# Two transformer blocks: dilated attention, GQA, bidirectional RWKV and expert-lookup MLPs

A Trainium2 kernel in Tile, and a series of changes to it. Each change is traced through the code, then its result is given.

The kernel holds 256 tokens as 16 feature tiles of 128 partitions. Each weight block is loaded by DMA and split into a high and a low F32R half by ScalarE and VectorE. `product` then multiplies it on TensorE in three terms per K-step into one `psA` buffer. Most split activations live in the 64-slot ring `hl`; scratch PSUM comes from the pools `psS`, `psQ`, `psR` and `psS2`, opened one after another beside `psA`, where every tag of a pool takes `bufs` banks. The phases are attention with gating and convolution, a squared-ReLU MLP, grouped attention, a chunked two-direction RWKV recurrence, and a product-key expert layer. No semaphore is written by hand: dependencies tracked per tile order the engines, and a tile takes a slot at its first write and returns it after its last access.

## The inputs

The reference program's inputs, by name, type and shape:

~~~text
x: float32 [1, 256, 2048]
attn_norm: float32 [1, 2048]
w_in: float32 [1, 2048, 5632]
sgu_w: float32 [1, 8, 128, 128]
sgu_b: float32 [1, 8, 128]
conv_w: float32 [1, 3, 768]
q_norm: float32 [1, 64]
k_norm: float32 [1, 64]
w_out: float32 [1, 2048, 2048]
mlp_norm: float32 [1, 2048]
w_mlp_in: float32 [1, 2048, 8192]
w_mlp_out: float32 [1, 8192, 2048]
w_in_2: float32 [1, 2048, 5248]
mu_prev_2: float32 [1, 3712]
mu_next_2: float32 [1, 3712]
w0_2: float32 [1, 2, 1024]
w2_2: float32 [1, 2, 96, 1024]
a0_2: float32 [1, 2, 1024]
a2_2: float32 [1, 2, 96, 1024]
g2_2: float32 [1, 256, 1024]
k_k_2: float32 [1, 1024]
k_a_2: float32 [1, 1024]
r_k_2: float32 [1, 16, 64]
lnx_w_2: float32 [1, 1024]
lnx_b_2: float32 [1, 1024]
q_norm_w_2: float32 [1, 64]
k_norm_w_2: float32 [1, 64]
w_out_2: float32 [1, 2048, 2048]
norm1_w_2: float32 [1, 2048]
norm2_w_2: float32 [1, 2048]
w_pq_2: float32 [1, 2048, 2048]
sub_keys_2: float32 [1, 8, 2, 128, 128]
u_tab_2: float32 [1, 16384, 2048]
v_tab_2: float32 [1, 16384, 2048]
normf_w_2: float32 [2048]
~~~

## The kernel

This version passes the check below.

~~~python
import math
import numpy as np
import concourse.bass as bass
from concourse import mybir
F32 = mybir.dt.float32
F32R = mybir.dt.float32r
F16 = mybir.dt.float16
U32 = mybir.dt.uint32
AF = mybir.ActivationFunctionType
ALU = mybir.AluOpType
AX = mybir.AxisListType
PSUM = bass.MemoryType.PSUM
ADD, SUB, MUL = ALU.add, ALU.subtract, ALU.mult
P = 128
T = 256
EPS = 1e-6
GN_EPS = 64e-5
DECAY = math.exp(-0.5)
NA = 56
NS = 16
_VEC = [
    ("attn_norm", 16), ("mlp_norm", 16), ("norm1", 16), ("norm2", 16), ("normf", 16),
    ("conv_w", 18), ("qn1", 1), ("kn1", 1), ("qn2", 1), ("kn2", 1),
    ("mu_prev", 29), ("mu_next", 29), ("a0", 16), ("k_k", 8), ("k_a", 8), ("r_k", 8),
    ("lnx_w", 8), ("lnx_b", 8),
]
VOFF = {}
_o = 0
for _n, _w in _VEC:
    VOFF[_n] = _o
    _o += _w
NVEC = _o
ORD1 = []
for _i in (0, 2, 4, 1, 3, 5):
    ORD1 += [("q", _i, 26 + _i), ("k", _i, 32 + _i), ("v", _i, 38 + _i)]
for _i in range(4):
    ORD1 += [("au", _i, _i), ("av", _i, 4 + _i)]
for _i in range(6):
    ORD1 += [("c", _i, 14 + _i), ("x", _i, 20 + _i), ("b", _i, 8 + _i)]
KORD1 = list(range(10, 16)) + list(range(0, 10))
ORD2 = [("gk", 0, 37), ("gk", 1, 38), ("gv", 0, 39), ("gv", 1, 40)]
ORD2 += [("gq", _i, 29 + _i) for _i in range(8)]
ORD2 += [("lo", _i, 24 + _i) for _i in range(3)] + [("gl", _i, 27 + _i) for _i in range(2)]
for _i in range(8):
    ORD2 += [("rk", _i, 8 + _i), ("rr", _i, _i), ("rv", _i, 16 + _i)]
def _consts():
    f = np.float32
    i = np.arange(P)
    same = (i[:, None] // 64 == i[None] // 64)
    c = {}
    c["ident"] = np.eye(P, dtype=f)
    c["blk1"] = same.astype(f)
    c["ones"] = np.ones((P, P), f)
    c["iota"] = np.broadcast_to(i.astype(f), (P, P))
    c["tril"] = (i[:, None] <= i[None]).astype(f)
    t = np.arange(T)
    for g, (w, d) in enumerate(((128, 1), (512, 4), (2048, 16))):
        q, s = t[:, None], t[None]
        ok = (s <= q) & (s >= q - w) & ((q - s) % d == 0)
        m = np.where(ok, 0.0, -1e30).astype(f)
        c[f"dil{g}"] = np.concatenate([m[:P, :P], m[P:]], 1)
    inv = (10000.0 ** (-np.arange(0, 32, 2, dtype=f) / f(32))).astype(f)
    rows = (t // 64).astype(f)
    cols = (t % 64).astype(f)
    cos = np.zeros((P, T), f)
    sin = np.zeros((P, T), f)
    rot = np.zeros((P, P), f)
    for p in range(P):
        n = p % 64
        pos = rows if n < 32 else cols
        a = (pos * inv[n % 16]).astype(f)
        cos[p], sin[p] = np.cos(a), np.sin(a)
        if n % 32 < 16:
            rot[p + 16, p] = -1.0
        else:
            rot[p - 16, p] = 1.0
    c["cos"], c["sin"], c["rot"] = cos, sin, rot
    sw = np.zeros((P, P), f)
    sw[(i + 64) % P, i] = 1.0
    c["swap"] = sw
    ck = same
    c["trif"] = (ck & (i[:, None] <= i[None])).astype(f)
    c["trib"] = (ck & (i[:, None] >= i[None])).astype(f)
    s64, t64 = (i % 64)[:, None], np.arange(64)[None]
    c["ptm"] = np.concatenate([s64 < t64, s64 <= t64, s64 > t64, s64 >= t64], 1).astype(f)
    id2 = (s64 == t64).astype(f)
    c["id2"] = id2
    lv = []
    for b in (1, 2, 4, 8, 16, 32):
        pair = (s64 // (2 * b) == t64 // (2 * b))
        lo = pair & ((s64 // b) % 2 == 1) & ((t64 // b) % 2 == 0)
        up = pair & ((s64 // b) % 2 == 0) & ((t64 // b) % 2 == 1)
        lv.append(np.concatenate([lo, up], 1))
    c["lvl"] = np.concatenate(lv, 1).astype(f)
    c["lvl1t"] = np.concatenate([lv[0][:, 64:], lv[0][:, :64]], 1).astype(f)
    return c
C_G = ["ident", "blk1", "ones"]
C_1 = ["tril", "dil0", "dil1", "dil2"]
C_Q = ["rot", "swap", "cos", "sin"]
C_R = ["trif", "trib", "ptm", "id2", "lvl", "lvl1t"]
C_P = ["iota"]
def _pack(names, c):
    return np.ascontiguousarray(np.concatenate([c[n] for n in names], 1))
def _offs(names, c):
    off, o = {}, 0
    for n in names:
        off[n] = (o, c[n].shape[1])
        o += c[n].shape[1]
    return off, o
def pack_inputs(inp):
    A = {k: np.asarray(v) for k, v in inp.items()}
    asc = np.ascontiguousarray
    r = {}
    def cols(v):
        return v.reshape(-1, P).T
    def dup(v):
        return np.concatenate([v.reshape(64, 1), v.reshape(64, 1)], 0)
    def blocks(w, order=None):
        kk, n = w.shape
        b = w.reshape(kk // P, P, n // P, P).transpose(2, 1, 0, 3)
        return b if order is None else b[order]
    r["xT"] = asc(A["x"][0].T.reshape(16, P, T).transpose(1, 0, 2))
    parts = {
        "attn_norm": cols(A["attn_norm"][0]), "mlp_norm": cols(A["mlp_norm"][0]),
        "norm1": cols(A["norm1_w_2"][0]), "norm2": cols(A["norm2_w_2"][0]),
        "normf": cols(A["normf_w_2"]), "conv_w": cols(A["conv_w"][0]),
        "qn1": dup(A["q_norm"][0]), "kn1": dup(A["k_norm"][0]),
        "qn2": dup(A["q_norm_w_2"][0]), "kn2": dup(A["k_norm_w_2"][0]),
        "mu_prev": cols(A["mu_prev_2"][0]), "mu_next": cols(A["mu_next_2"][0]),
        "a0": cols(A["a0_2"][0]), "k_k": cols(A["k_k_2"][0]), "k_a": cols(A["k_a_2"][0]),
        "r_k": cols(A["r_k_2"][0]), "lnx_w": cols(A["lnx_w_2"][0]), "lnx_b": cols(A["lnx_b_2"][0]),
    }
    r["vec"] = asc(np.concatenate([parts[n] for n, _ in _VEC], 1))
    r["w1"] = asc(blocks(A["w_in"][0], [o[2] for o in ORD1]))
    wo = A["w_out"][0].reshape(16, P, 2048)[KORD1].reshape(2048, 2048)
    r["wo1"] = asc(blocks(wo))
    r["wm1"] = asc(blocks(A["w_mlp_in"][0]))
    r["wm2"] = asc(A["w_mlp_out"][0].reshape(4, 16, P, 16, P).transpose(0, 3, 2, 1, 4))
    r["w2"] = asc(blocks(A["w_in_2"][0], [o[2] for o in ORD2]))
    r["wo2"] = asc(blocks(A["w_out_2"][0]).reshape(16, P, 2, 8, P).transpose(2, 0, 1, 3, 4))
    r["wpq"] = asc(blocks(A["w_pq_2"][0]))
    r["ut"] = asc(A["u_tab_2"][0].reshape(P, P, 16, P).transpose(0, 3, 2, 1))
    r["vt"] = asc(A["v_tab_2"][0].reshape(16, 8, P, 8, 2, P).transpose(0, 3, 2, 4, 1, 5))
    r["sgw"] = asc(A["sgu_w"][0].transpose(2, 0, 1))
    r["sgb"] = asc(A["sgu_b"][0])
    r["skT"] = asc(A["sub_keys_2"][0].reshape(16, P, P).transpose(2, 0, 1))
    lora = np.zeros((8, P, 10, P), np.float32)
    w2, a2, g2 = A["w2_2"][0], A["a2_2"][0], A["g2_2"][0]
    def put(slot, r0, src):
        lora[:, r0:r0 + src.shape[0], slot, :] = src.reshape(src.shape[0], 8, P).transpose(1, 0, 2)
    put(0, 0, w2[0])
    put(1, 96, w2[1][:32])
    put(2, 0, w2[1][32:])
    put(3, 64, a2[0][:64])
    put(4, 0, a2[0][64:])
    put(5, 32, a2[1])
    put(6, 0, g2[:P])
    put(7, 0, g2[P:])
    put(8, 0, np.broadcast_to(A["w0_2"][0][0], (P, 1024)))
    put(9, 0, np.broadcast_to(A["w0_2"][0][1], (P, 1024)))
    r["lora"] = lora
    c = _consts()
    for n, names in (("cg", C_G), ("c1", C_1), ("cq", C_Q), ("cr", C_R), ("cp", C_P)):
        r[n] = _pack(names, c)
    return r
def unpack_output(o):
    return np.ascontiguousarray(o.transpose(1, 0, 2).reshape(2048, T).T).reshape(1, T, 2048)
def mega(tc, a, out, tap=lambda *x: None, stop=None):
    nc = tc.nc
    V, S, G, TE = nc.vector, nc.scalar, nc.gpsimd, nc.tensor
    cs = _consts()
    counter = [0]
    def nm(s):
        counter[0] += 1
        return f"{s}_{counter[0]}"
    def tt(o, x, y, op, eng=V):
        eng.tensor_tensor(o, x, y, op=op)
    pools = []
    def openp(name, side="left", **kw):
        pools.append(tc.alloc_tile_pool(name=name, side=side, **kw))
        return pools[-1]
    def closep(*ps_):
        for q in ps_ or pools[::-1]:
            pools.remove(q)
            q.release()
    cp = openp("const", bufs=1)
    stream = openp("stream", bufs=2)
    hl = openp("hl", bufs=64)
    nrm = openp("nrm", bufs=1)
    xp = openp("xres", side="right", bufs=1)
    psA = openp("psA", bufs=2, space=PSUM)
    psS = openp("psS", bufs=2, space=PSUM)
    vec = cp.tile([P, NVEC], F32, name="vec")
    x = [xp.tile([P, T], F32, name=f"x{j}") for j in range(16)]
    for j in range(16):
        nc.sync.dma_start(x[j], a["xT"][:, j])
    nc.sync.dma_start(vec, a["vec"])
    def load_consts(pool, names, src):
        off, n = _offs(names, cs)
        t = pool.tile([P, n], F32, name=nm(src))
        nc.sync.dma_start(t, a[src])
        return {k: t[:, o:o + w] for k, (o, w) in off.items()}
    cg = load_consts(cp, C_G, "cg")
    ident, blk1, ones = cg["ident"], cg["blk1"], cg["ones"]
    epsv = cp.tile([P, 3], F32, name="epsv")
    V.memset(epsv[:, 0:1], EPS)
    V.memset(epsv[:, 1:2], GN_EPS)
    V.memset(epsv[:, 2:3], 0.0)
    eps, gneps = epsv[:, 0:1], epsv[:, 1:2]
    cur = {"x": x, "ps": (psS, "norm")}
    def vcol(name, i=0):
        return vec[:, VOFF[name] + i:VOFF[name] + i + 1]
    def ps(shape=(P, 512)):
        pool, tag = cur["ps"]
        return pool.tile(list(shape), F32, name=nm("ps"), tag=tag)
    def ps_tag(tag, pool=psS):
        cur["ps"] = (pool, tag)
    def slot(dt=F32):
        return hl.tile([P, T], dt, name=nm("sl"), tag="hl")
    def stage(w_ap, nk):
        raw = stream.tile([P, 16, P], F32, name=nm("raw"), tag="raw", bufs=3)
        nc.sync.dma_start(raw[:, :nk], w_ap)
        res = []
        for h in range(nk // 8):
            H = stream.tile([P, 8, P], F32R, name=nm("wH"), tag="wH")
            L = stream.tile([P, 8, P], F32R, name=nm("wL"), tag="wL")
            rr = raw[:, 8 * h:8 * h + 8]
            S.copy(H, rr)
            tt(L, rr, H, SUB)
            res.append((H, L))
        return res
    def product(halves, xs):
        acc = psA.tile([P, T], F32, name=nm("acc"), tag="acc")
        n = 8 * len(halves)
        for k in range(n):
            H, L = halves[k // 8]
            xH, xL = xs[k]
            TE.matmul(acc, H[:, k % 8], xH, start=k == 0, stop=False)
            TE.matmul(acc, H[:, k % 8], xL, start=False, stop=False)
            TE.matmul(acc, L[:, k % 8], xH, start=False, stop=k == n - 1)
        return acc
    def block(w_ap, xs):
        return product(stage(w_ap, len(xs)), xs)
    def split(src, alloc=slot):
        H, L = alloc(F32R), alloc(F32R)
        S.copy(H, src)
        tt(L, src, H, SUB)
        return H, L
    def rsqrt(pool, src, scale, bias, least=None, tiles=None):
        v, r, q = tiles or (pool.tile([P, T], F32, name=nm("rs"), tag=f"rs{k}", bufs=1) for k in range(3))
        if least is None:
            S.activation(v, src, AF.Identity, bias=bias, scale=scale)
        else:
            V.tensor_scalar(v, src, least, None, op0=ALU.max)
        S.activation(r, v, AF.Ln)
        S.activation(r, r, AF.Exp, scale=-0.5)
        S.activation(q, r, AF.Square)
        tt(q, q, v, MUL)
        V.tensor_scalar(q, q, -0.5, 1.5, op0=MUL, op1=ADD)
        return r, q
    class Norm:
        def __init__(self, pool, gname):
            self.pool, self.g, self.xs, self.acc = pool, gname, [], None
        def add(self, j, scaled=True):
            x = cur["x"]
            sq = self.pool.tile([P, T], F32, name=nm("sq"), tag="nsq", bufs=1)
            if self.acc is None:
                self.acc = self.pool.tile([P, T], F32, name=nm("ssq"), tag="ssq", bufs=1)
                S.activation(self.acc, x[j], AF.Square)
            else:
                S.activation(sq, x[j], AF.Square)
                tt(self.acc, self.acc, sq, ADD)
            if scaled:
                g = vcol(self.g, j)
                H, L = slot(F32R), slot(F32R)
                S.activation(H, x[j], AF.Copy, scale=g)
                V.scalar_tensor_tensor(L, x[j], g, H, op0=MUL, op1=SUB)
                self.xs.append((H, L))
        def rstd(self):
            s = ps()
            TE.matmul(s[:, :T], ones, self.acc, start=True, stop=True)
            r, q = rsqrt(self.pool, s[:, :T], 1.0 / 2048, eps)
            y = self.pool.tile([P, T], F32, name=nm("rstd"), tag="rstd", bufs=2)
            tt(y, r, q, MUL)
            return y
    def head_norm(pool, src, g, tag):
        sq = pool.tile([P, T], F32, name=nm("hsq"), tag="hsq", bufs=2)
        S.activation(sq, src, AF.Square)
        s = ps()
        TE.matmul(s[:, :T], blk1, sq, start=True, stop=True)
        r, q = rsqrt(pool, s[:, :T], 1.0 / 64, eps)
        V.scalar_tensor_tensor(src, src, g, r, op0=MUL, op1=MUL)
        tt(src, src, q, MUL)
    S.preload_act_table_set("natural_log_exp_and_others")
    p1 = openp("p1", bufs=1)
    c1 = load_consts(p1, C_1, "c1")
    n1 = Norm(nrm, "attn_norm")
    for j in range(16):
        n1.add(j)
    rstd = n1.rstd()
    wsT = p1.tile([P, 8, P], F32, name="wsT")
    nc.sync.dma_start(wsT, a["sgw"])
    tt(wsT, wsT, c1["tril"].unsqueeze(1).to_broadcast([P, 8, P]), MUL)
    sgb = p1.tile([P, 4, P], F32, name="sgb")
    for h in range(8):
        b0 = 64 * (h % 2)
        nc.sync.dma_start(sgb[b0:b0 + 64, h // 2], a["sgb"][h:h + 1, :].to_broadcast([64, P]))
    y1 = [None] * 16
    st_mx = p1.tile([P, 2, 3, 4], F32, name="st_mx")
    st_den = p1.tile([P, 2, 3, 4], F32, name="st_den")
    qn, kn, vtok, Es, us, zc = {}, {}, {}, {}, {}, {}
    def attn_scores(i):
        g, jp = i // 2, i % 2
        ps_tag("att")
        for h in range(2):
            s = ps()
            b = slice(64 * h, 64 * h + 64)
            TE.matmul(s[:, :P], qn[i][b, :P], kn[i][b, :P], start=True, stop=True)
            TE.matmul(s[:, P:3 * P], qn[i][b, P:], kn[i][b, :], start=True, stop=True)
            e = p1.tile([P, 3 * P], F32, name=nm("E"), tag="E", bufs=8)
            V.scalar_tensor_tensor(e, s[:, :3 * P], 0.125, c1[f"dil{g}"], op0=MUL, op1=ADD)
            for t_, sl in enumerate((slice(0, P), slice(P, 3 * P))):
                k = 2 * h + t_
                mx = st_mx[:, jp, g, k:k + 1]
                V.tensor_reduce(mx, e[:, sl], axis=AX.X, op=ALU.max)
                nmx = p1.tile([P, 1], F32, name=nm("nmx"), tag="nmx", bufs=4)
                V.tensor_scalar(nmx, mx, -1.0, None, op0=MUL)
                S.activation(e[:, sl], e[:, sl], AF.Exp, bias=nmx, accum_out=st_den[:, jp, g, k:k + 1])
            Es[i, h] = e
        ps_tag("norm")
    def attn_out(jp):
        lse = p1.tile([P, 3, 4], F32, name=nm("lse"), tag="lse", bufs=2)
        mm = p1.tile([P, 4], F32, name=nm("mm"), tag="mm", bufs=2)
        S.activation(lse, st_den[:, jp], AF.Ln)
        tt(lse, lse, st_mx[:, jp], ADD)
        V.tensor_reduce(mm, lse.rearrange("p g c -> p c g"), axis=AX.X, op=ALU.max)
        tt(lse, lse, mm.unsqueeze(1).to_broadcast([P, 3, 4]), SUB)
        S.activation(lse, lse, AF.Exp)
        V.tensor_reduce(mm, lse.rearrange("p g c -> p c g"), axis=AX.X, op=ADD)
        dd = p1.tile([P, 3, 4], F32, name=nm("dd"), tag="dd", bufs=2)
        tt(dd, st_den[:, jp], mm.unsqueeze(1).to_broadcast([P, 3, 4]), MUL)
        V.reciprocal(dd, dd)
        tt(dd, dd, lse, MUL)
        for g in range(3):
            i = 2 * g + jp
            ps_tag("out")
            o = ps()
            ps_tag("att")
            for h in range(2):
                pt = ps()
                e = Es[i, h]
                for t_, sl in enumerate((slice(0, P), slice(P, 3 * P))):
                    V.tensor_scalar(e[:, sl], e[:, sl], dd[:, g, 2 * h + t_:2 * h + t_ + 1], None, op0=MUL)
                for n in range(3):
                    TE.transpose(pt[:, n * P:n * P + P], e[:, n * P:n * P + P], ident)
                pts = p1.tile([P, 3 * P], F32, name=nm("pts"), tag="pts", bufs=2)
                S.copy(pts, pt[:, :3 * P])
                b = slice(64 * h, 64 * h + 64)
                TE.matmul(o[b, :T], vtok[i][:, 0, b], pts[:, :T], start=True, stop=False)
                TE.matmul(o[b, P:T], vtok[i][:, 1, b], pts[:, T:], start=False, stop=True)
            y1[KORD1.index(10 + i)] = split(o[:, :T])
        ps_tag("norm")
    def to_tok(pool, src, tag, bufs):
        s = ps([P, 2, P])
        for t_ in range(2):
            TE.transpose(s[:, t_], src[:, t_ * P:t_ * P + P], ident)
        d = pool.tile([P, 2, P], F32, name=nm(tag), tag=tag, bufs=bufs)
        S.copy(d, s)
        return d
    for bi, (kind, i, _) in enumerate(ORD1):
        acc = block(a["w1"][bi], n1.xs)
        if kind in "qk":
            d = p1.tile([P, T], F32, name=nm("qk"), tag="a" + kind, bufs=2)
            tt(d, acc, rstd, MUL)
            head_norm(p1, d, vcol(kind + "n1"), kind)
            (qn if kind == "q" else kn)[i] = d
        elif kind == "v":
            d = p1.tile([P, T], F32, name=nm("v"), tag="av", bufs=2)
            tt(d, acc, rstd, MUL)
            vtok[i] = to_tok(p1, d, "vtok", 4)
            attn_scores(i)
            if i in (4, 5):
                attn_out(i % 2)
        elif kind == "au":
            us[i] = p1.tile([P, T], F32, name=nm("us"), tag="us", bufs=2)
            tt(us[i], acc, rstd, MUL)
        elif kind == "av":
            d = p1.tile([P, T], F32, name=nm("v"), tag="av", bufs=2)
            tt(d, acc, rstd, MUL)
            vt = to_tok(p1, d, "vtok", 4)
            ps_tag("att")
            m = ps([P, 2, P])
            ps_tag("norm")
            for h in range(2):
                b = slice(64 * h, 64 * h + 64)
                for c in range(2):
                    TE.matmul(m[b, c], vt[:, c, b], wsT[:, 2 * i + h], start=True, stop=True)
            d = p1.tile([P, T], F32, name=nm("ya"), tag="ya", bufs=2)
            d3 = d.rearrange("p (c i) -> p c i", c=2)
            tt(d3, m, sgb[:, i].unsqueeze(1).to_broadcast([P, 2, P]), ADD)
            tt(d, d, us[i], MUL)
            y1[KORD1.index(i)] = split(d)
        elif kind == "c":
            zc[i] = p1.tile([P, T], F32, name=nm("c"), tag="cc", bufs=2)
            tt(zc[i], acc, rstd, MUL)
        elif kind == "x":
            z = p1.tile([P, T + 2], F32, name=nm("z"), tag="zc", bufs=2)
            V.memset(z[:, 0:2], 0.0)
            tt(z[:, 2:], acc, rstd, MUL)
            tt(z[:, 2:], z[:, 2:], zc[i], MUL)
            zc[i] = z
        else:
            z = zc[i]
            d = p1.tile([P, T], F32, name=nm("yb"), tag="yb", bufs=2)
            V.tensor_scalar(d, z[:, 2:], vcol("conv_w", 12 + i), None, op0=MUL)
            V.scalar_tensor_tensor(d, z[:, 1:T + 1], vcol("conv_w", 6 + i), d, op0=MUL, op1=ADD)
            V.scalar_tensor_tensor(d, z[:, 0:T], vcol("conv_w", i), d, op0=MUL, op1=ADD)
            b = p1.tile([P, T], F32, name=nm("bs"), tag="bs", bufs=2)
            tt(b, acc, rstd, MUL)
            tt(d, d, b, MUL)
            y1[KORD1.index(4 + i)] = split(d)
    if stop == "y1":
        for k in range(16):
            tap(f"y1_{KORD1[k]}", y1[k][0])
        return closep()
    n2 = Norm(nrm, "mlp_norm")
    for j in range(16):
        acc = block(a["wo1"][j], y1)
        tt(x[j], x[j], acc, ADD)
        n2.add(j)
    rstd = n2.rstd()
    closep(p1)
    for j in range(16):
        tap(f"x1_{j}", x[j])
    pm = openp("pm", bufs=2)
    n3 = Norm(nrm, "norm1")
    xd = tc.dram_tile([16, P, T], F32, name="xmid")
    for q in range(4):
        hid = []
        for j in range(16):
            acc = block(a["wm1"][16 * q + j], n2.xs)
            d = pm.tile([P, T], F32, name=nm("hd"), tag="hd")
            V.scalar_tensor_tensor(d, acc, 0.0, rstd, op0=ALU.max, op1=MUL)
            S.activation(d, d, AF.Square)
            hid.append(split(d))
        for j in range(16):
            acc = block(a["wm2"][q, j], hid)
            tt(x[j], x[j], acc, ADD)
            if q == 3:
                n3.add(j)
                nc.sync.dma_start(xd[j], x[j])
    rstd = n3.rstd()
    for j in range(16):
        tap(f"x2_{j}", x[j])
    closep(pm, xp)
    if stop == "x2":
        return closep()
    closep(psS)
    psQ = openp("psQ", bufs=2, space=PSUM)
    def ps_tag(tag, pool=psQ):
        cur["ps"] = (pool, tag)
    pq = openp("pq", bufs=1)
    cq = load_consts(pq, C_Q, "cq")
    y2 = [None] * 16
    kr, vk = {}, {}
    def rope(d, tag, bufs):
        s = ps()
        TE.matmul(s[:, :T], cq["rot"], d, start=True, stop=True)
        u = pq.tile([P, T], F32, name=nm("ru"), tag="ru", bufs=2)
        tt(u, s[:, :T], cq["sin"], MUL)
        o = pq.tile([P, T], F32, name=nm(tag), tag=tag, bufs=bufs)
        tt(o, d, cq["cos"], MUL)
        tt(o, o, u, ADD)
        return o
    def gqa(i, qr):
        kv = i // 2
        ps_tag("out")
        o = ps()
        for h in range(2):
            ps_tag("att")
            s = ps([P, 2, T])
            b = slice(64 * h, 64 * h + 64)
            for t_ in range(2):
                TE.matmul(s[:, t_], qr[b, t_ * P:t_ * P + P], kr[kv, h][b, :], start=True, stop=True)
            mx = pq.tile([P, 2], F32, name=nm("gmx"), tag="gmx", bufs=2)
            V.tensor_reduce(mx, s, axis=AX.X, op=ALU.max)
            V.tensor_scalar(mx, mx, -0.125, None, op0=MUL)
            den = pq.tile([P, 2], F32, name=nm("gden"), tag="gden", bufs=2)
            e = pq.tile([P, 2, T], F32, name=nm("gE"), tag="gE", bufs=3)
            for t_ in range(2):
                S.activation(e[:, t_], s[:, t_], AF.Exp, bias=mx[:, t_:t_ + 1], scale=0.125,
                             accum_out=den[:, t_:t_ + 1])
            V.reciprocal(den, den)
            pt = ps([P, 2, T])
            for t_ in range(2):
                V.tensor_scalar(e[:, t_], e[:, t_], den[:, t_:t_ + 1], None, op0=MUL)
                for s_ in range(2):
                    TE.transpose(pt[:, s_, t_ * P:t_ * P + P], e[:, t_, s_ * P:s_ * P + P], ident)
            pts = pq.tile([P, 2, T], F32, name=nm("gpt"), tag="gpt", bufs=2)
            S.copy(pts, pt)
            vb = slice(64 * (kv % 2), 64 * (kv % 2) + 64)
            for s_ in range(2):
                TE.matmul(o[b, :T], vk[kv // 2][:, s_, vb], pts[:, s_], start=s_ == 0, stop=s_ == 1)
        y2[8 + i] = slot()
        ps_tag("norm")
        S.copy(y2[8 + i], o[:, :T])
    nblk = 0
    ps_tag("norm")
    for kind, i, _ in ORD2[:12]:
        acc = block(a["w2"][nblk], n3.xs)
        nblk += 1
        d = pq.tile([P, T], F32, name=nm("gd"), tag="gd", bufs=3)
        tt(d, acc, rstd, MUL)
        if kind == "gv":
            vk[i] = to_tok(pq, d, "gvt", 2)
            continue
        head_norm(pq, d, vcol("kn2" if kind == "gk" else "qn2"), kind)
        if kind == "gk":
            k = rope(d, "gkr", 2)
            s = ps()
            TE.matmul(s[:, :T], cq["swap"], k, start=True, stop=True)
            k2 = pq.tile([P, T], F32, name=nm("gks"), tag="gks", bufs=2)
            S.copy(k2, s[:, :T])
            kr[2 * i, 0], kr[2 * i, 1] = k, k2
            kr[2 * i + 1, 0], kr[2 * i + 1, 1] = k2, k
        else:
            gqa(i, rope(d, "gqr", 2))
    closep(pq)
    closep(psQ)
    psR = openp("psR", bufs=2, space=PSUM)
    def ps_tag(tag, pool=psR):
        cur["ps"] = (pool, tag)
    ps_tag("prep")
    pr = openp("pr", bufs=1)
    cr = load_consts(pr, C_R, "cr")
    ptm = cr["ptm"].rearrange("p (d k t) -> p d k t", d=2, k=2)
    lvl = cr["lvl"].rearrange("p (b d t) -> p b d t", b=6, d=2)
    lvl1t = cr["lvl1t"].rearrange("p (d t) -> p d t", d=2)
    id2 = cr["id2"]
    omka = pr.tile([P, 8], F32, name="omka")
    V.tensor_scalar(omka, vec[:, VOFF["k_a"]:VOFF["k_a"] + 8], -1.0, 1.0, op0=MUL, op1=ADD)
    muc = pr.tile([P, 29], F32, name="muc")
    tt(muc, vec[:, VOFF["mu_prev"]:VOFF["mu_prev"] + 29], vec[:, VOFF["mu_next"]:VOFF["mu_next"] + 29], ADD)
    V.tensor_scalar(muc, muc, -1.0, 1.0, op0=MUL, op1=ADD)
    rk2 = pr.tile([P, 8], F32, name="rk2")
    V.tensor_scalar(rk2, vec[:, VOFF["r_k"]:VOFF["r_k"] + 8], 0.5, None, op0=MUL)
    id16 = pr.tile([P, 64], F16, name="id16")
    V.tensor_copy(id16, id2)
    y2[:8] = [slot() for _ in range(8)]
    scr = {n: slot() for n in ("kk", "bon0", "bon1", "gat0", "gat1", "Y0", "Y1", "aa0", "aa1", "kd",
                               "ra", "rb", "rc", "sa", "sb", "sc")}
    def shifted(acc, ci, dst):
        z = pr.tile([P, T + 2], F32, name=nm("zp"), tag="zp", bufs=2)
        V.memset(z[:, 0:1], 0.0)
        V.memset(z[:, T + 1:T + 2], 0.0)
        tt(z[:, 1:T + 1], acc, rstd, MUL)
        S.activation(dst, z[:, 1:T + 1], AF.Copy, scale=muc[:, ci:ci + 1])
        V.scalar_tensor_tensor(dst, z[:, 0:T], vcol("mu_prev", ci), dst, op0=MUL, op1=ADD)
        V.scalar_tensor_tensor(dst, z[:, 2:T + 2], vcol("mu_next", ci), dst, op0=MUL, op1=ADD)
    lo, gl = [], []
    for kind, i, ci in ORD2[12:17]:
        acc = block(a["w2"][nblk], n3.xs)
        nblk += 1
        d = pr.tile([P, T], F32, name=nm("lo"))
        shifted(acc, ci, d)
        if kind == "lo":
            if i == 0:
                S.activation(d, d, AF.Tanh)
            elif i == 1:
                S.activation(d[0:64], d[0:64], AF.Tanh)
            lo.append(d)
        else:
            S.activation(d, d, AF.Sigmoid)
            gl.append(d)
    def rwkv_pair(p, r, k, vpad):
        lw = pr.tile([P, 10, P], F32, name=nm("lora"), tag="lora")
        nc.sync.dma_start(lw, a["lora"][p])
        v = vpad[:, 64:64 + T]
        kk = scr["kk"]
        bon, gat, y = (scr[f"{n}{p % 2}"] for n in ("bon", "gat", "Y"))
        rs = [scr[n] for n in ("ra", "rb", "rc")]
        rs2 = [scr[n] for n in ("sa", "sb", "sc")]
        def pair_tile(tag, bufs=2):
            return pr.tile([P, 2, 4, 64], F32, name=nm(tag), tag=tag, bufs=bufs)
        sws, aas = [], []
        for d in range(2):
            zw = ps([P, 2, P])
            for t_ in range(2):
                tl = slice(t_ * P, t_ * P + P)
                if d == 0:
                    TE.matmul(zw[:, t_], lo[0][:, tl], lw[:, 0], start=True, stop=True)
                else:
                    TE.matmul(zw[:, t_], lo[0][:, tl], lw[:, 1], start=True, stop=False)
                    TE.matmul(zw[:, t_], lo[1][:, tl], lw[:, 2], start=False, stop=True)
            sw = pr.tile([P, 2, P], F32, name=nm("sw"), tag="sw", bufs=2)
            tt(sw, zw, lw[:, 8 + d].unsqueeze(1).to_broadcast([P, 2, P]), ADD)
            S.activation(sw, sw, AF.Sigmoid)
            sws.append(sw)
            za = ps()
            if d == 0:
                TE.matmul(za[:, :T], lw[:, 3], lo[1], start=True, stop=False)
                TE.matmul(za[:, :T], lw[:, 4], lo[2], start=False, stop=True)
            else:
                TE.matmul(za[:, :T], lw[:, 5], lo[2], start=True, stop=True)
            aa = scr[f"aa{d}"]
            sig = S.activation(aa, za[:, :T], AF.Sigmoid, bias=vcol("a0", 8 * d + p))
            aas.append(aa)
        S.activation(kk, k, AF.Copy, scale=vcol("k_k", p))
        S.activation(rs[2], kk, AF.Square)
        s = ps()
        TE.matmul(s[:, :T], blk1, rs[2], start=True, stop=True)
        nr, nq = rsqrt(None, s[:, :T], None, None, least=1e-24, tiles=rs)
        tt(kk, kk, nr, MUL)
        tt(kk, kk, nq, MUL)
        UV = pr.tile([P, 2, 2, 4, 64], F32, name=nm("UV"), tag="UV", bufs=2)
        vs = ps()
        vs2 = ps()
        for w in range(5):
            d = vs[:, w * P:w * P + P] if w < 4 else vs2[:, :P]
            TE.transpose(d, vpad[:, 64 * w:64 * w + P], ident)
        vw = vs.rearrange("p (w h i) -> p w h i", w=4, h=2)
        vw2 = vs2[:, :P].rearrange("p (h i) -> p h i", h=2)
        for d in range(2):
            S.copy(UV[64:128, d, 0], vw[64:128, :, 0])
            S.copy(UV[0:64, d, 1, 0:3], vw[0:64, 1:4, 1])
            S.copy(UV[0:64, d, 1, 3], vw2[0:64, 1])
        s = ps()
        TE.matmul(s[:, :T], lw[:, 6], gl[0], start=True, stop=False)
        TE.matmul(s[:, :T], lw[:, 7], gl[1], start=False, stop=True)
        S.copy(gat, s[:, :T])
        kr_ = pr.tile([P, 2, 4, 2, 64], F32, name=nm("kr"), tag="kr", bufs=2)
        pc = pr.tile([P, 2, 4], F32, name=nm("pc"), tag="pc", bufs=2)
        ATK = pr.tile([P, 2, 2, 4, 64], F32, name=nm("ATK"), tag="ATK", bufs=2)
        RT = pr.tile([P, 2, 2, 4, 64], F32, name=nm("RT"), tag="RT", bufs=2)
        MkT = pair_tile("MkT", 1)
        LTs = pair_tile("LTs")
        c4 = lambda z: z.rearrange("p (c t) -> p c t", c=4)
        for d in range(2):
            sw, aa = sws[d], aas[d]
            cum = ps([P, 2, P])
            for t_ in range(2):
                TE.matmul(cum[:, t_], sw[:, t_], cr["trif" if d == 0 else "trib"], start=True, stop=True)
            cv = cum.rearrange("p a (b t) -> p (a b) t", b=2)
            pp = pr.tile([P, 4, 65], F32, name=nm("pp"), tag="pp")
            edge = 0 if d == 0 else 64
            V.memset(pp[:, :, edge:edge + 1], 1.0)
            cur = pp[:, :, 1:65] if d == 0 else pp[:, :, 0:64]
            prv = pp[:, :, 0:64] if d == 0 else pp[:, :, 1:65]
            S.activation(cur, cv, AF.Exp, scale=-DECAY)
            pi = pr.tile([P, 4, 64], F32, name=nm("pi"), tag="pi")
            S.activation(pi, cv, AF.Exp, scale=DECAY)
            V.tensor_copy(pc[:, d], pp[:, :, 64 - edge])
            kd = (bon, scr["kd"])[d]
            S.activation(kd, aa, AF.Identity, bias=omka[:, p:p + 1], scale=vcol("k_a", p))
            tt(kd, kd, k, MUL)
            tt(aa, aa, kk, MUL)
            ak = pr.tile([P, 4, 3, 64], F32, name=nm("ak"), tag="ak")
            tt(ak[:, :, 0], c4(aa), pi, MUL)
            tt(ak[:, :, 1], c4(kd), pi, MUL)
            S.copy(ak[:, :, 2], ak[:, :, 0])
            if d == 1:
                tt(bon, bon, kd, ADD)
            tt(kr_[:, d, :, 0], c4(kk), prv, MUL)
            tt(kr_[:, d, :, 1], c4(r), cur, MUL)
            for h in range(2):
                b = slice(64 * h, 64 * h + 64)
                m = ps([P, 4, 2, 64])
                for c in range(4):
                    TE.matmul(m[:, c], ak[b, c, h:h + 2, :], kr_[b, d, c], start=True, stop=True)
                ob = slice(64 - 64 * h, 128 - 64 * h)
                bc = lambda rows, kind: ptm[rows, d, kind].unsqueeze(1).to_broadcast([64, 4, 64])
                tt(LTs[b, d], m[b, :, 0], bc(b, 0), MUL)
                tt(MkT[ob, d], m[ob, :, 0], bc(ob, 0), MUL)
                tt(RT[:, d, h], m[:, :, 1], ptm[:, d, 1].unsqueeze(1).to_broadcast([P, 4, 64]), MUL)
            for c in range(4):
                S.activation(ak[:, c], ak[:, c], AF.Copy, scale=pc[:, d, c:c + 1])
            for h in range(2):
                b = slice(64 * h, 64 * h + 64)
                tr = ps([P, 4, 64])
                for c in range(4):
                    TE.transpose(tr[:, c], ak[b, c, h:h + 2, :], ident[b, b])
                S.copy(ATK[:, d, h], tr)
        V.scalar_tensor_tensor(bon, r, rk2[:, p:p + 1], bon, op0=MUL, op1=MUL)
        s = ps()
        TE.matmul(s[:, :T], blk1, bon, start=True, stop=True)
        tt(bon, s[:, :T], v, MUL)
        w = ps([P, 2, 4, 64])
        for d in range(2):
            for c in range(4):
                for h in range(2):
                    ob = slice(64 - 64 * h, 128 - 64 * h)
                    TE.matmul(w[64 * h:64 * h + 64, d, c], MkT[ob, d, c], UV[ob, d, h, c], start=True, stop=True)
        Bk = pair_tile("Bk")
        S.mul(Bk, w, -1.0)
        ps_tag("inv")
        def packs(z):
            return z.rearrange("p d c t -> p (d c) t")
        def mm(lhs, rhs):
            w = ps([P, 2, 4, 64])
            w8, l8 = packs(w), packs(lhs)
            for n in range(8):
                for b in (slice(0, 64), slice(64, 128)):
                    TE.matmul(w8[b, n], l8[b, n], rhs[b] if rhs is id16 else packs(rhs)[b, n], start=True, stop=True)
            return w
        def half(tag):
            return pr.tile([P, 2, 4, 64], F16, name=nm(tag), tag=tag)
        def bmask(m):
            return m.unsqueeze(2).to_broadcast([P, 2, 4, 64])
        idb = id2.unsqueeze(1).unsqueeze(1).to_broadcast([P, 2, 4, 64])
        LT16, T16, TT16, W16 = half("LT16"), half("T16"), half("TT16"), half("W16")
        S.copy(LT16, LTs)
        w = mm(LT16, id16)
        tt(W16, w, bmask(lvl[:, 0]), MUL)
        tt(T16, idb, W16, SUB)
        tt(TT16, LTs, bmask(lvl1t), MUL)
        tt(TT16, idb, TT16, SUB)
        Tm, TTm = pair_tile("Tm", 1), pair_tile("TTm", 1)
        for b in range(1, 6):
            w = mm(LT16, T16)
            tt(W16, w, bmask(lvl[:, b]), MUL)
            w = mm(TT16, W16)
            w2 = mm(W16, TT16)
            tt(T16 if b < 5 else Tm, T16, w, SUB)
            tt(TT16 if b < 5 else TTm, TT16, w2, SUB)
        w = mm(LTs, Tm)
        tt(Tm, idb, Tm, SUB)
        tt(Tm, Tm, w, SUB)
        w = mm(Tm, TTm)
        Q = pair_tile("Q", 1)
        tt(Q, TTm, w, ADD)
        w = mm(Tm, Q)
        TTf = pair_tile("TTf")
        tt(TTf, TTm, w, ADD)
        ps_tag("rec")
        Y = c4(y)
        St = [None, None]
        for step in range(4):
            for d in range(2):
                c = step if d == 0 else 3 - step
                s0 = St[d]
                bn = Bk[:, d, c]
                if s0 is not None:
                    bps = ps()
                    for h in range(2):
                        b = slice(64 * h, 64 * h + 64)
                        TE.matmul(bps[b, :64], kr_[b, d, c, 0], s0[b], start=True, stop=True)
                    tt(bn, bn, bps[:, :64], SUB)
                ups = ps()
                for h in range(2):
                    b = slice(64 * h, 64 * h + 64)
                    TE.matmul(ups[b, :64], TTf[b, d, c], bn[b], start=True, stop=True)
                V.tensor_copy(UV[0:64, d, 0, c], ups[0:64, :64])
                S.copy(UV[64:128, d, 1, c], ups[64:128, :64])
                if step < 3:
                    sps = ps()
                    for h in range(2):
                        b = slice(64 * h, 64 * h + 64)
                        TE.matmul(sps[b, :64], ATK[:, d, h, c], UV[:, d, h, c], start=True, stop=True)
                    s1 = pr.tile([P, 64], F32, name=nm("S"), tag=f"S{d}", bufs=2)
                    if s0 is None:
                        V.tensor_copy(s1, sps[:, :64])
                    else:
                        V.scalar_tensor_tensor(s1, s0, pc[:, d, c:c + 1], sps[:, :64], op0=MUL, op1=ADD)
                    St[d] = s1
                yps = ps()
                for h in range(2):
                    b = slice(64 * h, 64 * h + 64)
                    TE.matmul(yps[b, :64], UV[:, d, h, c], RT[:, d, h, c], start=True, stop=s0 is None)
                    if s0 is not None:
                        TE.matmul(yps[b, :64], s0[b], kr_[b, d, c, 1], start=False, stop=True)
                if step < 2:
                    V.tensor_copy(Y[:, c], yps[:, :64])
                else:
                    tt(Y[:, c], Y[:, c], yps[:, :64], ADD)
        tap(f"yrw_{p}", y)
        s = ps()
        TE.matmul(s[:, :T], blk1, y, start=True, stop=True)
        V.scalar_tensor_tensor(y, s[:, :T], -1.0 / 64, y, op0=MUL, op1=ADD)
        S.activation(rs2[2], y, AF.Square)
        s = ps()
        TE.matmul(s[:, :T], blk1, rs2[2], start=True, stop=True)
        nr, nq = rsqrt(None, s[:, :T], 1.0 / 64, gneps, tiles=rs2)
        V.scalar_tensor_tensor(y, y, vcol("lnx_w", p), nr, op0=MUL, op1=MUL)
        tt(y, y, nq, MUL)
        V.scalar_tensor_tensor(y, y, vcol("lnx_b", p), bon, op0=ADD, op1=ADD)
        ps_tag("prep")
        tt(y2[p], y, gat, MUL)
    for p in range(8):
        t = {}
        for kind, i, ci in ORD2[17 + 3 * p:20 + 3 * p]:
            acc = block(a["w2"][nblk], n3.xs)
            nblk += 1
            if kind == "rv":
                d = pr.tile([P, 384], F32, name=nm("vp"), tag="vp", bufs=2)
                G.memset(d[:, 0:64], 0.0)
                G.memset(d[:, 64 + T:], 0.0)
                shifted(acc, ci, d[:, 64:64 + T])
            else:
                d = pr.tile([P, T], F32, name=nm(kind), tag=kind, bufs=2)
                shifted(acc, ci, d)
            t[kind] = d
        rwkv_pair(p, t["rr"], t["rk"], t["rv"])
    if stop == "y2":
        for k in range(16):
            tap(f"y2_{k}", y2[k])
        return closep()
    n4 = Norm(nrm, "norm2")
    y2[8:] = [split(z) for z in y2[8:]]
    x = cur["x"] = [slot() for _ in range(16)]
    for j in range(16):
        nc.sync.dma_start(x[j], xd[j])
        acc = block(a["wo2"][1, j], y2[8:])
        tt(x[j], x[j], acc, ADD)
    y2[:8] = [split(z) for z in y2[:8]]
    for j in range(16):
        acc = block(a["wo2"][0, j], y2[:8])
        tt(x[j], x[j], acc, ADD)
        n4.add(j)
    rstd = n4.rstd()
    closep(pr, psR)
    psS = openp("psS2", bufs=6, space=PSUM)
    cur["ps"] = (psS, "ps")
    for j in range(16):
        tap(f"x3_{j}", x[j])
    pe = openp("pe", bufs=1)
    def tmp(dt=F32):
        return pe.tile([P, T], dt, name=nm("sl"), tag="sl", bufs=NS)
    c_p = load_consts(pe, C_P, "cp")
    iota = c_p["iota"]
    gd = tc.dram_tile([16, P, P * 16], F32, name="gates")
    skT = pe.tile([P, 16, P], F32, name="skT", tag="gbuf", bufs=2)
    nc.sync.dma_start(skT, a["skT"])
    def small(dt=F32):
        return slot(dt).rearrange("p (a h k) -> p a h k", a=2, h=8)
    sv = [small(), small()]
    si = [small(U32), small(U32)]
    sif = [small(), small()]
    best, ci_, cidx = small(), small(U32), small(U32)
    cif = [small(), small()]
    e12 = [small(), small()]
    def top16(vals, idx, src, n):
        t2 = tmp()
        V.max(vals[:, 0:8], src)
        V.max_index(idx[:, 0:8], vals[:, 0:8], src)
        V.match_replace(t2[:, :n], vals[:, 0:8], src, -3e38)
        V.max(vals[:, 8:16], t2[:, :n])
        V.max_index(idx[:, 8:16], vals[:, 8:16], t2[:, :n])
    def route_head(h):
        for t_ in range(2):
            cand = tmp()
            c3 = cand.rearrange("p (a b) -> p a b", a=16)
            tt(c3, sv[0][:, t_, h].unsqueeze(2).to_broadcast([P, 16, 16]),
               sv[1][:, t_, h].unsqueeze(1).to_broadcast([P, 16, 16]), ADD)
            top16(best[:, t_, h], ci_[:, t_, h], cand, T)
            V.tensor_scalar(cidx[:, t_, h], ci_[:, t_, h], 4, None, op0=ALU.logical_shift_right)
            V.tensor_copy(cif[0][:, t_, h], cidx[:, t_, h])
            V.tensor_scalar(cidx[:, t_, h], ci_[:, t_, h], 15, None, op0=ALU.bitwise_and)
            V.tensor_copy(cif[1][:, t_, h], cidx[:, t_, h])
            for q in range(2):
                V.tensor_copy(sif[q][:, t_, h], si[q][:, t_, h])
                oh = tmp()
                o3 = oh.rearrange("p (a b) -> p a b", a=16)
                tt(o3, cif[q][:, t_, h].unsqueeze(2).to_broadcast([P, 16, 16]),
                   iota[:, 0:16].unsqueeze(1).to_broadcast([P, 16, 16]), ALU.is_equal)
                tt(o3, o3, sif[q][:, t_, h].unsqueeze(1).to_broadcast([P, 16, 16]), MUL)
                V.tensor_reduce(e12[q][:, t_, h], o3, axis=AX.X, op=ADD)
    for n in range(16):
        h, half = n // 2, n % 2
        acc = block(a["wpq"][n], n4.xs)
        q = tmp()
        tt(q, acc, rstd, MUL)
        s = ps([P, 2, P])
        for t_ in range(2):
            TE.matmul(s[:, t_], q[:, t_ * P:t_ * P + P], skT[:, n], start=True, stop=True)
        sc = tmp()
        S.copy(sc, s.rearrange("p a n -> p (a n)"))
        for t_ in range(2):
            top16(sv[half][:, t_, h], si[half][:, t_, h], sc[:, t_ * P:t_ * P + P], P)
        if half == 1:
            route_head(h)
    gate = small()
    gs = pe.tile([P, 2, 8], F32, name="gs")
    for t_ in range(2):
        tt(gate[:, t_], best[:, t_], best[:, t_, :, 0:1].to_broadcast([P, 8, 16]), SUB)
    S.activation(gate, gate, AF.Exp)
    V.tensor_reduce(gs, gate, axis=AX.X, op=ADD)
    V.reciprocal(gs, gs)
    tt(gate, gate, gs.unsqueeze(3).to_broadcast([P, 2, 8, 16]), MUL)
    tap("e12a", e12[0].rearrange("p b c d -> p (b c d)"))
    tap("e12b", e12[1].rearrange("p b c d -> p (b c d)"))
    tap("gate", gate.rearrange("p b c d -> p (b c d)"))
    gt = {}
    for nme, src in (("e1", e12[0]), ("e2", e12[1]), ("g", gate)):
        s = ps([P, 2, P])
        for t_ in range(2):
            TE.transpose(s[:, t_], src[:, t_].rearrange("p h k -> p (h k)"), ident)
        d = tmp()
        S.copy(d, s.rearrange("p a n -> p (a n)"))
        gt[nme] = d
    gr = tmp(F32R)
    V.tensor_copy(gr, gt["g"])
    gh = tmp()
    V.tensor_copy(gh, gr)
    glo = tmp()
    tt(glo, gt["g"], gh, SUB)
    def gates_group(tg):
        st = pe.tile([P, P, 16], F32, name=nm("gst"), tag="gbuf", bufs=2)
        for t4 in range(4):
            s = ps([P, 4, P])
            for u in range(4):
                t = tg * 16 + t4 * 4 + u
                o2 = pe.tile([P, P], F32R, name=nm("oe"), tag="oe", bufs=3)
                dd = pe.tile([P, P], F32, name=nm("od"), tag="od", bufs=2)
                S.activation(dd, iota, AF.Abs, bias=gt["e2"][:, t:t + 1], scale=-1.0)
                S.activation(o2, dd, AF.Relu, bias=1.0, scale=-1.0)
                o1 = pe.tile([P, 2, P], F32R, name=nm("og"), tag="og", bufs=3)
                V.tensor_scalar(o1[:, 0], iota, gt["e1"][:, t:t + 1], gh[:, t:t + 1], op0=ALU.is_equal, op1=MUL)
                V.tensor_scalar(o1[:, 1], iota, gt["e1"][:, t:t + 1], glo[:, t:t + 1], op0=ALU.is_equal, op1=MUL)
                TE.matmul(s[:, u], o2, o1[:, 0], start=True, stop=False)
                TE.matmul(s[:, u], o2, o1[:, 1], start=False, stop=True)
            S.copy(st[:, :, t4 * 4:t4 * 4 + 4], s.rearrange("p u e -> p e u"))
        nc.sync.dma_start(gd[tg], st.rearrange("p e t -> p (e t)"))
    A = {}
    def u_block(e):
        acc = block(a["ut"][e], n4.xs)
        d = pe.tile([P, T], F32, name=nm("A"), tag="A", bufs=NA)
        tt(d, acc, rstd, MUL)
        S.activation(d, d, AF.Gelu)
        A[e] = d
    n5 = Norm(nrm, "normf")
    xg = []
    def v_group(g):
        gb = pe.tile([P, 16, 8, 16], F32, name=nm("gb"), tag="gbuf", bufs=2)
        nc.sync.dma_start(gb, gd.rearrange("g p c -> p g c")[:, :, g * P:g * P + P].rearrange("p g (e t) -> p g e t", e=8))
        xs = []
        for u in range(8):
            d = A.pop(8 * g + u)
            d3 = d.rearrange("p (g t) -> p g t", g=16)
            tt(d3, d3, gb[:, :, u], MUL)
            xs.append(split(d, (slot, tmp)[g % 2]))
        for dp in range(8):
            halves = stage(a["vt"][g, dp].rearrange("p a e c -> p (a e) c"), 16)
            for h in range(2):
                j = 2 * dp + h
                acc = product(halves[h:h + 1], xs)
                tt(x[j], x[j], acc, ADD)
                if g == 15:
                    n5.add(j, scaled=False)
                    d = slot()
                    S.activation(d, x[j], AF.Copy, scale=vcol("normf", j))
                    xg.append(d)
    for e in range(NA):
        u_block(e)
        if e % 3 == 2 and e // 3 < 16:
            gates_group(e // 3)
    for g in range(16):
        v_group(g)
        for e in range(NA + 8 * g, min(P, NA + 8 * g + 8)):
            u_block(e)
    rstd = n5.rstd()
    for j in range(16):
        tt(xg[j], xg[j], rstd, MUL, eng=V if j % 3 else G)
        nc.sync.dma_start(out[:, j], xg[j])
    closep()
_NAMES = ["xT", "vec", "w1", "wo1", "wm1", "wm2", "w2", "wo2", "wpq", "ut", "vt", "sgw", "sgb", "skT",
          "lora", "cg", "c1", "cq", "cr", "cp"]
def kernel(**inputs):
    import concourse.bacc as _bacc
    import concourse.tile as _tile
    from concourse.bass_utils import run_bass_kernel_spmd as _run
    packed = pack_inputs(inputs)
    nc = _bacc.Bacc("TRN2", target_bir_lowering=False, num_devices=1)
    arrays, args = {}, {}
    for name in _NAMES:
        v = np.ascontiguousarray(packed[name])
        arrays[f"in_{name}_dram"] = v
        args[name] = nc.dram_tensor(f"in_{name}_dram", v.shape, mybir.dt.from_np(v.dtype), kind="ExternalInput").ap()
    out = nc.dram_tensor("out_0_dram", (P, 16, T), F32, kind="ExternalOutput").ap()
    with _tile.TileContext(nc) as tc:
        mega(tc, args, out)
    r = _run(nc, [arrays], core_ids=[0])
    return unpack_output(r.results[0]["out_0_dram"])
~~~

## The check

Each version is built for the chip and then run in the instruction-level simulator with its race detector on. The run must end, and the outputs must be finite and agree with the reference within bounds. A version can fail by a data race (a PSUM bank conflict among them), a semaphore race, a deadlock, NaN or inf, wrong values, a read of memory that it has not written, or a refusal by the build. The simulator fills memory that was never written with NaN and refuses most reads of bytes that still belong to an earlier tile. Tile gives a tile its slot at its first write; tiles of one tag take their slots in the order in which the code first writes them, while other ready work may be reordered; a deadlock over slots is found when the kernel is built.

## Change 1, to the kernel above

~~~diff
--- before.py
+++ after.py
@@ -784,6 +784,7 @@
         tt(y, y, nq, MUL)
         V.scalar_tensor_tensor(y, y, vcol("lnx_b", p), bon, op0=ADD, op1=ADD)
         ps_tag("prep")
+        y2[p] = slot()
         tt(y2[p], y, gat, MUL)
     for p in range(8):
         t = {}
@@ -910,9 +911,7 @@
             for u in range(4):
                 t = tg * 16 + t4 * 4 + u
                 o2 = pe.tile([P, P], F32R, name=nm("oe"), tag="oe", bufs=3)
-                dd = pe.tile([P, P], F32, name=nm("od"), tag="od", bufs=2)
-                S.activation(dd, iota, AF.Abs, bias=gt["e2"][:, t:t + 1], scale=-1.0)
-                S.activation(o2, dd, AF.Relu, bias=1.0, scale=-1.0)
+                V.tensor_scalar(o2, iota, gt["e2"][:, t:t + 1], None, op0=ALU.is_equal)
                 o1 = pe.tile([P, 2, P], F32R, name=nm("og"), tag="og", bufs=3)
                 V.tensor_scalar(o1[:, 0], iota, gt["e1"][:, t:t + 1], gh[:, t:t + 1], op0=ALU.is_equal, op1=MUL)
                 V.tensor_scalar(o1[:, 1], iota, gt["e1"][:, t:t + 1], glo[:, t:t + 1], op0=ALU.is_equal, op1=MUL)
~~~

The change gives `y2[p]` a new `slot()` at the end of `rwkv_pair`, and builds `o2` in `gates_group` with one `is_equal` on VectorE in place of two ScalarE activations. Two things are to be checked: whether the 64 `hl` slots cover every tile live when `y2[p]` is first written, and whether `o2` holds an exact one-hot row of `gt["e2"]` for the matmul.

`hl` is opened with `bufs=64`. When `tt(y2[p], y, gat, MUL)` runs, `n3.xs` is 16 pairs, 32 tiles, read by each `block(a["w2"][nblk], n3.xs)`. `gqa` has written `y2[8]` to `y2[15]`, 8 tiles, and `scr` names 16. The tiles of `y2[:8] = [slot() for _ in range(8)]` are replaced by `y2[p] = slot()` before any write, so they never take a slot. At p = 7 eight late tiles are live: 32 + 8 + 16 + 8 = 64, which the ring holds.

`iota` holds 0 to 127 along the free dimension of every partition, and `gt["e2"][:, t:t + 1]` is one scalar per partition. That scalar is a sum of 16 products with one selected index below 128, an exact fp32 integer. The Trainium skill's PSUM page says transposes write the input dtype uncast, so `TE.transpose` keeps it. `is_equal` then gives 1.0 in one column and 0.0 in the rest, the row that `Relu(1 - |iota - e2|)` gives for integers. Both matmuls depend on that write of `o2`, so they read the exact row.

Verdict: it passes the check.

Result: the version passed the check.

## Change 2, on top of change 1

~~~diff
--- before.py
+++ after.py
@@ -189,7 +189,7 @@
     nrm = openp("nrm", bufs=1)
     xp = openp("xres", side="right", bufs=1)
     psA = openp("psA", bufs=2, space=PSUM)
-    psS = openp("psS", bufs=2, space=PSUM)
+    psS = openp("psS", bufs=6, space=PSUM)
     vec = cp.tile([P, NVEC], F32, name="vec")
     x = [xp.tile([P, T], F32, name=f"x{j}") for j in range(16)]
     for j in range(16):
@@ -207,7 +207,7 @@
     V.memset(epsv[:, 1:2], GN_EPS)
     V.memset(epsv[:, 2:3], 0.0)
     eps, gneps = epsv[:, 0:1], epsv[:, 1:2]
-    cur = {"x": x, "ps": (psS, "norm")}
+    cur = {"x": x, "ps": (psS, "ps")}
     def vcol(name, i=0):
         return vec[:, VOFF[name] + i:VOFF[name] + i + 1]
     def ps(shape=(P, 512)):
@@ -784,7 +784,6 @@
         tt(y, y, nq, MUL)
         V.scalar_tensor_tensor(y, y, vcol("lnx_b", p), bon, op0=ADD, op1=ADD)
         ps_tag("prep")
-        y2[p] = slot()
         tt(y2[p], y, gat, MUL)
     for p in range(8):
         t = {}
@@ -895,14 +894,14 @@
         s = ps([P, 2, P])
         for t_ in range(2):
             TE.transpose(s[:, t_], src[:, t_].rearrange("p h k -> p (h k)"), ident)
-        d = tmp()
+        d = slot()
         S.copy(d, s.rearrange("p a n -> p (a n)"))
         gt[nme] = d
-    gr = tmp(F32R)
+    gr = slot(F32R)
     V.tensor_copy(gr, gt["g"])
-    gh = tmp()
+    gh = slot()
     V.tensor_copy(gh, gr)
-    glo = tmp()
+    glo = slot()
     tt(glo, gt["g"], gh, SUB)
     def gates_group(tg):
         st = pe.tile([P, P, 16], F32, name=nm("gst"), tag="gbuf", bufs=2)
@@ -936,7 +935,7 @@
             d = A.pop(8 * g + u)
             d3 = d.rearrange("p (g t) -> p g t", g=16)
             tt(d3, d3, gb[:, :, u], MUL)
-            xs.append(split(d, (slot, tmp)[g % 2]))
+            xs.append(split(d))
         for dp in range(8):
             halves = stage(a["vt"][g, dp].rearrange("p a e c -> p (a e) c"), 16)
             for h in range(2):
~~~

The change sets `psS` to six buffers with initial tag "ps", drops the late `slot()` for `y2[p]`, and moves the `gt` tiles, `gr`, `gh`, `glo` and the `v_group` splits of odd groups to `hl`. Two things are to be checked: whether the `hl` slots suffice for every tile live through `v_group`, and whether the tags used in `psS` fit in PSUM beside `psA`.

`y2[:8] = [slot() for _ in range(8)]` still supplies each `y2[p]`: 32 tiles of `n3.xs`, 16 of `y2` and 16 of `scr` make 64. In `v_group(0)`, `x` has 16 slots, `n4.xs` 32 and the eight splits 16, again 64. The tiles `gt["e1"]`, `gt["e2"]`, `gh` and `glo` are read last in `gates_group(15)`, issued at e = 47, ahead of `v_group(0)`, so their slots come back without any help from it. `n4.xs` ends with `u_block(127)` after `v_group(8)`, which leaves room for the 16 tiles of `xg` at g = 15. The ring suffices.

`psS` has `bufs=6`, and `cur` starts at "ps". `n1.rstd()` takes "ps"; `attn_scores` uses "att" and then sets "norm"; `attn_out` uses "out". Each tag holds tiles of 512 fp32, one 2 KiB bank, so the pool needs 4 × 6 = 24 banks, 48 KiB per partition.

PSUM has 8 banks, and `psA` keeps 2 for "acc". Six banks are left for 24; the raised `bufs` alone, under three tags, would need 18. The pool has no place.

Verdict: the build refuses it.

Result: the version was refused by the build.

~~~text
ValueError: Not enough space for pool "psS" with 48 kb per partition, max_allocated=0 in MemoryType.PSUM. There was 6 banks left
  Pool allocated at kernel.py:180
  line 978, in kernel: mega(tc, args, out)
  line 962, in mega: closep()
  line 185, in closep: q.release()
~~~

## Change 3, on top of change 1

~~~diff
--- before.py
+++ after.py
@@ -189,7 +189,7 @@
     nrm = openp("nrm", bufs=1)
     xp = openp("xres", side="right", bufs=1)
     psA = openp("psA", bufs=2, space=PSUM)
-    psS = openp("psS", bufs=2, space=PSUM)
+    psS = openp("psS", bufs=6, space=PSUM)
     vec = cp.tile([P, NVEC], F32, name="vec")
     x = [xp.tile([P, T], F32, name=f"x{j}") for j in range(16)]
     for j in range(16):
@@ -207,14 +207,12 @@
     V.memset(epsv[:, 1:2], GN_EPS)
     V.memset(epsv[:, 2:3], 0.0)
     eps, gneps = epsv[:, 0:1], epsv[:, 1:2]
-    cur = {"x": x, "ps": (psS, "norm")}
+    cur = {"x": x, "ps": (psS, "ps")}
     def vcol(name, i=0):
         return vec[:, VOFF[name] + i:VOFF[name] + i + 1]
     def ps(shape=(P, 512)):
         pool, tag = cur["ps"]
         return pool.tile(list(shape), F32, name=nm("ps"), tag=tag)
-    def ps_tag(tag, pool=psS):
-        cur["ps"] = (pool, tag)
     def slot(dt=F32):
         return hl.tile([P, T], dt, name=nm("sl"), tag="hl")
     def stage(w_ap, nk):
@@ -311,7 +309,6 @@
     qn, kn, vtok, Es, us, zc = {}, {}, {}, {}, {}, {}
     def attn_scores(i):
         g, jp = i // 2, i % 2
-        ps_tag("att")
         for h in range(2):
             s = ps()
             b = slice(64 * h, 64 * h + 64)
@@ -327,7 +324,6 @@
                 V.tensor_scalar(nmx, mx, -1.0, None, op0=MUL)
                 S.activation(e[:, sl], e[:, sl], AF.Exp, bias=nmx, accum_out=st_den[:, jp, g, k:k + 1])
             Es[i, h] = e
-        ps_tag("norm")
     def attn_out(jp):
         lse = p1.tile([P, 3, 4], F32, name=nm("lse"), tag="lse", bufs=2)
         mm = p1.tile([P, 4], F32, name=nm("mm"), tag="mm", bufs=2)
@@ -343,9 +339,7 @@
         tt(dd, dd, lse, MUL)
         for g in range(3):
             i = 2 * g + jp
-            ps_tag("out")
             o = ps()
-            ps_tag("att")
             for h in range(2):
                 pt = ps()
                 e = Es[i, h]
@@ -359,7 +353,6 @@
                 TE.matmul(o[b, :T], vtok[i][:, 0, b], pts[:, :T], start=True, stop=False)
                 TE.matmul(o[b, P:T], vtok[i][:, 1, b], pts[:, T:], start=False, stop=True)
             y1[KORD1.index(10 + i)] = split(o[:, :T])
-        ps_tag("norm")
     def to_tok(pool, src, tag, bufs):
         s = ps([P, 2, P])
         for t_ in range(2):
@@ -388,9 +381,7 @@
             d = p1.tile([P, T], F32, name=nm("v"), tag="av", bufs=2)
             tt(d, acc, rstd, MUL)
             vt = to_tok(p1, d, "vtok", 4)
-            ps_tag("att")
             m = ps([P, 2, P])
-            ps_tag("norm")
             for h in range(2):
                 b = slice(64 * h, 64 * h + 64)
                 for c in range(2):
@@ -546,7 +537,6 @@
     V.tensor_scalar(rk2, vec[:, VOFF["r_k"]:VOFF["r_k"] + 8], 0.5, None, op0=MUL)
     id16 = pr.tile([P, 64], F16, name="id16")
     V.tensor_copy(id16, id2)
-    y2[:8] = [slot() for _ in range(8)]
     scr = {n: slot() for n in ("kk", "bon0", "bon1", "gat0", "gat1", "Y0", "Y1", "aa0", "aa1", "kd",
                                "ra", "rb", "rc", "sa", "sb", "sc")}
     def shifted(acc, ci, dst):
~~~

The change gives `psS` six buffers under one tag "ps", removes the first `ps_tag` and its calls, and drops the early `y2[:8]` slots. Two things are to be checked: whether `o` and the `pt` tiles in `attn_out` obtain and release their shared slots without a circular wait, and whether every remaining use of `ps_tag` and `y2[:8]` follows a definition.

`psS` now has one tag and six buffers, 6 banks, and `psA` has 2: all 8 banks of PSUM. In `attn_out` the first writes come in the order `pt` for h = 0 (the transposes), `o`, then `pt` for h = 1. `S.copy(pts, pt[:, :3 * P])` frees each `pt` without any later PSUM tile. `o` stays until `split(o[:, :T])` and needs the `pt` of h = 1 first; `o` and the two `pt` tiles hold at most three of six slots. Tiles of `Norm.rstd`, `head_norm`, `to_tok` and `attn_scores`, and `m` of the "av" blocks, are read without waiting on a later one, so no circle forms.

All calls of `ps_tag` ahead of `closep(psS)` are gone, and `cur["ps"]` stays `(psS, "ps")` through `n3.rstd()`. The first definition left is `def ps_tag(tag, pool=psQ)`, and `ps_tag("norm")` follows it before the loop over `ORD2[:12]`.

`y2 = [None] * 16` precedes `rwkv_pair`, where `y2[p] = slot()` stands before `tt(y2[p], y, gat, MUL)`. All eight exist before `split(z) for z in y2[:8]`, and 32 + 8 + 16 + 8 = 64 slots cover them.

Verdict: it passes the check.

Result: the version passed the check.

## Change 4, on top of change 1

~~~diff
--- before.py
+++ after.py
@@ -784,7 +784,6 @@
         tt(y, y, nq, MUL)
         V.scalar_tensor_tensor(y, y, vcol("lnx_b", p), bon, op0=ADD, op1=ADD)
         ps_tag("prep")
-        y2[p] = slot()
         tt(y2[p], y, gat, MUL)
     for p in range(8):
         t = {}
@@ -895,14 +894,14 @@
         s = ps([P, 2, P])
         for t_ in range(2):
             TE.transpose(s[:, t_], src[:, t_].rearrange("p h k -> p (h k)"), ident)
-        d = tmp()
+        d = slot()
         S.copy(d, s.rearrange("p a n -> p (a n)"))
         gt[nme] = d
-    gr = tmp(F32R)
+    gr = slot(F32R)
     V.tensor_copy(gr, gt["g"])
-    gh = tmp()
+    gh = slot()
     V.tensor_copy(gh, gr)
-    glo = tmp()
+    glo = slot()
     tt(glo, gt["g"], gh, SUB)
     def gates_group(tg):
         st = pe.tile([P, P, 16], F32, name=nm("gst"), tag="gbuf", bufs=2)
@@ -936,7 +935,7 @@
             d = A.pop(8 * g + u)
             d3 = d.rearrange("p (g t) -> p g t", g=16)
             tt(d3, d3, gb[:, :, u], MUL)
-            xs.append(split(d, (slot, tmp)[g % 2]))
+            xs.append(split(d))
         for dp in range(8):
             halves = stage(a["vt"][g, dp].rearrange("p a e c -> p (a e) c"), 16)
             for h in range(2):
~~~

The change drops the late `slot()` for `y2[p]` and takes the `gt` tiles, `gr`, `gh`, `glo` and every `v_group` split from `hl`, none of them from the `tmp` ring. Two things are to be checked: whether each `y2[p]` has a tile of its own when `rwkv_pair` writes it, and whether the 64 `hl` slots cover all tiles live while `u_block`, `gates_group` and `v_group` run.

`y2[:8] = [slot() for _ in range(8)]` makes eight separate tiles. `rwkv_pair` is called for p = 0 to 7, and `tt(y2[p], y, gat, MUL)` is the only write of each. The reader, `split(z) for z in y2[:8]`, comes after all eight pairs. With 32 tiles of `n3.xs`, 8 from `gqa` and 16 in `scr`, the eight bring `hl` to 64, so each `y2[p]` has its own slot.

In the expert phase `x` holds 16 slots and `n4.xs` 32. When the `gt` tiles are written, only `e12` and `gate` of the small tiles still have readers: 48 + 3 + 6 = 57. The other eleven were read last in `route_head` or in the subtraction of `best`, which wait on no `gt` tile.

`gates_group(15)`, issued at e = 47, is the last reader of `gt["e1"]`, `gt["e2"]`, `gh` and `glo`. The 16 split tiles of `v_group(0)` then make 64. The next group's splits wait for that group's products, which take no `hl` slot. `n4.xs` ends at `u_block(127)`, after g = 8, so the 16 `xg` tiles fit at g = 15.

Verdict: it passes the check.

Result: the version passed the check.

## Change 5, on top of change 3

~~~diff
--- before.py
+++ after.py
@@ -670,7 +670,8 @@
                 for c in range(4):
                     TE.transpose(tr[:, c], ak[b, c, h:h + 2, :], ident[b, b])
                 S.copy(ATK[:, d, h], tr)
-        V.scalar_tensor_tensor(bon, r, rk2[:, p:p + 1], bon, op0=MUL, op1=MUL)
+        tt(bon, bon, r, MUL)
+        V.tensor_scalar(bon, bon, rk2[:, p:p + 1], None, op0=MUL)
         s = ps()
         TE.matmul(s[:, :T], blk1, bon, start=True, stop=True)
         tt(bon, s[:, :T], v, MUL)
@@ -682,7 +683,6 @@
                     TE.matmul(w[64 * h:64 * h + 64, d, c], MkT[ob, d, c], UV[ob, d, h, c], start=True, stop=True)
         Bk = pair_tile("Bk")
         S.mul(Bk, w, -1.0)
-        ps_tag("inv")
         def packs(z):
             return z.rearrange("p d c t -> p (d c) t")
         def mm(lhs, rhs):
@@ -721,7 +721,6 @@
         w = mm(Tm, Q)
         TTf = pair_tile("TTf")
         tt(TTf, TTm, w, ADD)
-        ps_tag("rec")
         Y = c4(y)
         St = [None, None]
         for step in range(4):
@@ -773,7 +772,6 @@
         V.scalar_tensor_tensor(y, y, vcol("lnx_w", p), nr, op0=MUL, op1=MUL)
         tt(y, y, nq, MUL)
         V.scalar_tensor_tensor(y, y, vcol("lnx_b", p), bon, op0=ADD, op1=ADD)
-        ps_tag("prep")
         y2[p] = slot()
         tt(y2[p], y, gat, MUL)
     for p in range(8):
@@ -808,9 +806,7 @@
         tt(x[j], x[j], acc, ADD)
         n4.add(j)
     rstd = n4.rstd()
-    closep(pr, psR)
-    psS = openp("psS2", bufs=6, space=PSUM)
-    cur["ps"] = (psS, "ps")
+    closep(pr)
     for j in range(16):
         tap(f"x3_{j}", x[j])
     pe = openp("pe", bufs=1)
~~~

The change splits the `bon` product into two instructions, keeps `rwkv_pair` on tag "prep", and leaves `psR` open in place of `psS2` for the later phases. Two things are to be checked: whether the two "prep" buffers suffice for all PSUM tiles live at once in `rwkv_pair` and after it, and whether `bon` still equals the product of `r`, `rk2` and the summed keys.

`psR` has `bufs=2` and only tag "prep", so it and `psA` take 4 of 8 banks. `vs` and `vs2` fill both slots and are read by `S.copy` alone. In the inversion, `w = mm(LT16, T16)` is read to make `W16`, which `mm(TT16, W16)` needs, so its slot is free for the pair `w` and `w2`; two `tt` lines read that pair without another PSUM tile. In the recurrence `bps` is read into `bn` before `ups` is multiplied, `ups` is copied to `UV` before `sps` and `yps`, and each of those is read straight away. `zw`, `za`, `cum`, `m`, `tr` and each `s` are likewise read into SBUF without a later PSUM tile, so no reader waits on a third tile.

`closep(pr)` leaves `psR` open and `cur["ps"]` at "prep". `route_head` uses no PSUM; the score, transpose and `gates_group` tiles are each read by one `S.copy`, so two buffers still serve.

`bon` takes the first direction's keys through `kd = (bon, scr["kd"])[d]` and the second's by `tt(bon, bon, kd, ADD)`. The two new lines multiply it by `r`, then by `rk2[:, p:p + 1]`, elementwise in place. Only the order of factors differs, and the matmul with `blk1` depends on the second write.

Verdict: it passes the check.

Result: the version passed the check.
